# A change to a kernel

A Trainium2 kernel in raw Bass. Each change is traced through the code before it is run; then its result is given, and at the end why.

## The inputs

From the reference program:

~~~python
D_MODEL = 2048
BATCH = 1
SEQ = 256
DEPTH = 1
GRID_W = 64
CTX_LEN = 256
F32 = jnp.float32
N_BRANCH = 4
RMS_EPS = 1e-6
CONV_DIM = 512
CONV_WIDTH = 31
LN_EPS = 1e-5
SSD_HEADS = 12
SSD_HEAD_DIM = 64
SSD_DIM = SSD_HEADS * SSD_HEAD_DIM
SSD_GROUPS = 4
SSD_STATE = 128
SSD_CONV = 5
SSD_CHUNK = 128
SSD_XBC = SSD_DIM + 2 * SSD_GROUPS * SSD_STATE
SSD_IN = SSD_DIM + SSD_XBC + 2 * SSD_HEADS
FOURIER_GROUPS = 4
FOURIER_GROUP_DIM = 128
FOURIER_DIM = FOURIER_GROUPS * FOURIER_GROUP_DIM
RWKV_HEADS = 8
RWKV_HEAD_DIM = 64
RWKV_DIM = RWKV_HEADS * RWKV_HEAD_DIM
DECAY_LORA = 64
ICL_LORA = 64
GATE_LORA = 128
GN_EPS = 64e-5
RWKV_IN = 3 * RWKV_DIM + 2 * DECAY_LORA + ICL_LORA + GATE_LORA
RWKV_OFFSETS = [RWKV_DIM, 2 * RWKV_DIM, 3 * RWKV_DIM, 3 * RWKV_DIM + DECAY_LORA, 3 * RWKV_DIM + 2 * DECAY_LORA, 3 * RWKV_DIM + 2 * DECAY_LORA + ICL_LORA]
REC_IN = SSD_IN + RWKV_IN
IN_DIM = REC_IN + 2 * CONV_DIM + FOURIER_DIM + N_BRANCH * D_MODEL
D_FF = 4 * D_MODEL
def setup_inputs(seed=0):
    out = dict(first_inputs(seed))
    for name, value in second_inputs(seed + 1).items():
        if name != "x":
            out[name + "_2"] = value
    return out
def setup_inputs(seed=0):
    import zlib
    import numpy as np
    out = dict(_drawn_inputs(seed))
    spreads = {}
    factors = {'rwkv_k_k': 3.94,
     'b_ada_2': 8.0,
     'g_mix_2': 7.969,
     'b_f_2': 3.07,
     'pool_scale_2': 8.0,
     'lru_conv_b_2': 200.0,
     'lru_wa_2': 6.148,
     'lru_ba_2': 200.0,
     'lru_bi_2': 200.0,
     'lru_lambda_2': 2.819,
     'g_ffn_2': 7.356,
     'ffn_conv_b_2': 53.02}
    for name, (base, spread) in spreads.items():
        noise = np.random.default_rng([zlib.crc32(name.encode()), seed]).standard_normal(out[name].shape)
        drawn = base * np.exp(spread * noise) if base else spread * noise
        out[name] = __import__('jax').numpy.asarray(drawn.astype(out[name].dtype))
    for name, factor in factors.items():
        out[name] = (out[name] * factor).astype(out[name].dtype)
    return out
~~~

## The kernel

This version passes the check below. Parts that the changes do not touch are left out, as marked.

~~~python
from contextlib import ExitStack
import numpy as np
import concourse.bass as bass
from concourse import mybir
ALU = mybir.AluOpType
ACT = mybir.ActivationFunctionType
AX = mybir.AxisListType
F32 = mybir.dt.float32
F32R = mybir.dt.float32r
P = 128
D = 2048
T = 256
KT = D // P
TT = T // P
GRID_W = 64
ROWS = T // GRID_W
CONV, CONV_TAPS = 512, 31
SSD_H, SSD_P, SSD_G, SSD_N, SSD_TAPS = 12, 64, 4, 128, 5
SSD_DIM = SSD_H * SSD_P
SSD_XBC = SSD_DIM + 2 * SSD_G * SSD_N
SSD_IN = SSD_DIM + SSD_XBC + 2 * SSD_H
RW_H, RW_N, RW_DIM = 8, 64, 512
# ... lines 23 to 38 left out
CT = CONV // P
ST = SSD_DIM // P
FT = FFT // P
RT = RW_DIM // P
XT_TILES = SSD_XBC // P
SLOTS = 4
G_SLOTS = 2
UNIT = KT * P
PARTS2 = (16, 16, 12)
BO_K = CT + ST + FT + RT
def offsets(sizes):
    out, at = {}, 0
# ... lines 51 to 72 left out
SMALLS, SMALL_N = offsets([("w_aldt", KT * 88), ("w2", RW_DIM), ("a2", RW_DIM), ("g2", RW_DIM)])
SMALLS2, SMALL2_N = offsets([("wf", KT * AH), ("pool_w", 4 * P), ("lru_wa", 4 * P), ("lru_wi", 4 * P)])
def shape_constants():
# ... lines 76 to 92 left out
    for s in LEVELS:
        pair = (i // (2 * s) == t // (2 * s)) & (i // s != t // s)
# ... lines 95 to 109 left out
class Own:
    def __init__(self, eng, sem):
        self.eng, self.sem, self.n = eng, sem, 0
    def step(self, ins):
        ins.then_inc(self.sem, 1)
        self.n += 1
    def settle(self, back=0):
        if self.n > back:
            self.eng.wait_ge(self.sem, self.n - back)
class Banks:
    def __init__(self, full, free):
        self.full, self.free, self.used = full, free, [0] * len(full)
    def take(self, bank, n=1):
        first = self.used[bank]
        self.used[bank] += n
        return bank, first
def branch_kernel(nc, x_t, ctx_t, vecs, consts, smalls, smalls2, c_rows, mod_u, mod_r, ada_r, conv_u, ssd_u, rw_u, gate_u, bo_u, wo_u,
                  mlp_u, in2_u, out2_u, ffn_u, down2_u, out_t):
    ctx = ExitStack()
    with ctx:
        def sb(name, shape):
            return ctx.enter_context(nc.sbuf_tensor(name, shape, F32))
        def sem(name):
            return ctx.enter_context(nc.semaphore(name))
        def sb_and_parts(name, shape):
            with nc.sbuf_tensor(name, shape, F32) as plain:
                pass
# ... lines 137 to 143 stand in the diff
        rows_buf, c_row = rows4[:, 0:G_SLOTS, :], rows4[:, G_SLOTS:, :]
        g_acc = sb("g_acc", [P, G_SLOTS])
        csT = sb("csT", [P, KT, 2])
        modT = sb("modT", [P, 32, 2])
        modx = sb("modx", [P, 64])
        adaT = sb("adaT", [P, 96])
        coef = sb("coef", [P, 6 * KT])
        WORK = (nc.sbuf_bytes_remaining // 4) // 8 * 8 - 8
        work, work_parts = sb_and_parts("work", [P, WORK])
        ps = ctx.enter_context(nc.psum_tensor("ps", [P, 8, 512], F32))
# ... lines 154 to 156 left out
        def vec(name, a=0, b=None):
            o, n = VECS[name]
            return V[:, o + a:o + (n if b is None else b)]
        def eps(i):
            return kc("eps", i, i + 1)
        def w(at, n, **kw):
            v = work[:, at:at + n]
            assert at + n <= WORK, (at, n, WORK)
            if kw:
                names = list(kw)
                v = v.rearrange("p (" + " ".join(names) + " z) -> p " + " ".join(names) + " z", **kw)
            return v
# ... lines 169 to 173 left out
        W0 = BO_K * T
        w_ready = [sem(f"w_ready{s}") for s in range(SLOTS)]
        w_used = sem("w_used")
        bk = Banks([sem(f"bank_full{b}") for b in range(8)], [sem(f"bank_free{b}") for b in range(8)])
        pe_done = sem("pe_done")
        dve_done = sem("dve_done")
        act_done = sem("act_done")
        pool_done = sem("pool_done")
        vecs_in, x_in, consts_in, smalls_in = sem("vecs_in"), sem("x_in"), sem("consts_in"), sem("smalls_in")
        def full(eng, use):
            eng.wait_ge(bk.full[use[0]], use[1] + 1)
        def emptied(use, ins):
            ins.then_inc(bk.free[use[0]], 1)
        def evacuated(eng, use):
            eng.wait_ge(bk.free[use[0]], use[1] + 1)
        def acquire(pe, use, it=None, k=0):
            if it is not None:
                pe.wait_ge(bk.free[use[0]], it * k + use[1])
            elif use[1] > 0:
                pe.wait_ge(bk.free[use[0]], use[1])
        def unit_done(eng, u, it=0, k=0):
            eng.wait_ge(w_used, u + 1 + (it * k if k else 0))
        units = [0]
# ... lines 197 to 200 left out
        def slot(n):
            return ring[:, n % SLOTS, :]
        def fetch(sp, src, at, n, size=UNIT):
            def one(j, it, wait):
                u = at + j
                if wait:
                    sp.wait_ge(w_used, u - SLOTS + 1 + (4 * it if it is not None else 0))
                i = j if it is None else j + 4 * it
                sp.dma_start(slot(u)[:, 0:size], src[i][:, 0:size]).then_inc(w_ready[u % SLOTS], 16)
            first = 0
            if at < SLOTS:
                for j in range(SLOTS):
                    one(j, None, False)
                first = SLOTS
            if n - first >= 8:
                rounds = (n - first) // 4
# ... lines 217 to 222 left out
        def unit_ready(pe, u, it=0):
# ... lines 224 to 232 left out
        row_free, col_done = sem("row_free"), sem("col_done")
        c_row_in, c_row_sig, c_row_silu = (sem(n) for n in ("c_row_in", "c_row_sig", "c_row_silu"))
        ADA0 = 64
# ... lines 236 to 255 left out
        def column(dve, dst, bias, row, tile, k, it=None, step=0):
            j = tile % G_SLOTS
            off = it * step if it is not None else 0
            dve.wait_ge(rows_ready[j], off * 16 // G_SLOTS + 16 * (tile // G_SLOTS + 1) if it is None else
                        it * (16 * step // G_SLOTS) + 16 * (tile // G_SLOTS + 1))
            dve.wait_ge(col_done, off + tile + 1)
            dve.tensor_tensor_reduce(rows_buf[:, j, :], rows_buf[:, j, :], c_row[:, row, :], 1.0, 0.0, ALU.mult, ALU.add,
                                     g_acc[:, j:j + 1]).then_inc(row_free, 1)
            dve.wait_ge(row_free, off + tile + G_SLOTS + 1)
            dve.tensor_tensor(dst[:, bass.ds(off + k, 1)], g_acc[:, j:j + 1], bias[:, bass.ds(off + k, 1)], ALU.add).then_inc(col_done, 1)
# ... lines 266 to 273 left out
            def scalar(act, own):
                act.dma_start(V[:, :], vecs).then_inc(vecs_in, 16)
                act.dma_start(xT[:, :, :], x_t).then_inc(x_in, 16)
                act.dma_start(ctxT, ctx_t).then_inc(x_in, 16)
                act.dma_start(K[:, :], consts).then_inc(consts_in, 16)
                act.wait_ge(vecs_in, 16)
                act.activation(csT[:, :, :].rearrange("p k c -> p (k c)"), vec("c"), ACT.Sigmoid).then_inc(c_sig, 1)
            def vector(dve, own):
                dve.sem_inc(row_free, G_SLOTS)
                dve.sem_inc(col_done, G_SLOTS)
                dve.wait_ge(c_sig, 1)
                flat = csT[:, :, :].rearrange("p k c -> p (k c)")
                dve.tensor_tensor(flat, flat, vec("c"), ALU.mult).then_inc(c_silu, 1)
            def tensor(pe, own):
                pe.wait_ge(c_silu, 1)
                mod_pair(pe, None)
                with pe.Fori(1, 4) as it:
                    mod_pair(pe, it)
# ... lines 292 to 356 left out
        def gemm_pair(pe, u, rhs, outs, uses, it=None, k=0, step=0):
            for o in range(2):
                unit_ready(pe, u + o, it * (step // SLOTS) if it is not None else 0)
                if o < len(uses):
                    acquire(pe, uses[o], it, k)
                for kt in range(KT):
                    mm = pe.matmul(outs[o], wtile(u + o, kt), rhs(kt), start=kt == 0, stop=kt == KT - 1)
                mm.then_inc(w_used, 1)
        def main_rhs(kt):
# ... lines 366 to 368 left out
        def pair(b):
            return [ps[:, b, 0:T], ps[:, b, T:]]
# ... lines 371 to 387 left out
        conv_ready = sem("conv_ready")
        use_f1 = [bk.take(3 + g) for g in range(FT)]
        use_f2 = [bk.take(3 + g) for g in range(2)]
# ... lines 391 to 429 left out
            def scalar(act, own):
                for n in range(6):
                    unit_done(act, seg_cf + 2 * n + 1)
                    i = n % 2 * 2
                    dst, f = ((sgT, ACT.Sigmoid), (valT, ACT.Copy), (ufT, ACT.Copy))[n // 2]
                    emptied(cf_use[n], act.activation(flat(dst[:, i:i + 2, :]), ps[:, n % 2, :], f))
                for g in range(FT):
                    full(act, use_f1[g])
                    emptied(use_f1[g], act.activation(z1[:, g, :, :].rearrange("p l n -> p (l n)"), ps[:, 3 + g, :], ACT.Copy))
                for h in range(2):
                    full(act, use_f2[h])
                    emptied(use_f2[h], act.activation(flat(fftT[:, 2 * h:2 * h + 2, :]), ps[:, 3 + h, :], ACT.Copy))
# ... lines 442 to 698 left out
        xdd_ready, st_ready, m_ready, y_ready, yz_ready, ysq, ssd_ready = (sem(n) for n in (
# ... lines 700 to 702 left out
        class SsdScan:
# ... lines 704 to 778 left out
            def vector(dve, own):
# ... lines 780 to 784 left out
                for n in range(3):
# ... lines 786 to 793 left out
                    for d in range(2):
                        a = ORDER[d][n][0]
                        first = (0, 1)[d]
# ... lines 797 to 868 left out
        R0 = W0
# ... lines 870 to 872 left out
        G0 = R0 + 4608
# ... lines 874 to 886 left out
        y_tok = xflat[:, 3 * RT * T:].rearrange("p (a n) -> p a n", a=TT)
# ... lines 888 to 914 left out
        class RwIn:
# ... lines 916 to 1001 left out
            def vector(dve, own):
# ... lines 1003 to 1047 left out
                for j in range(RT):
                    rt = (rt_r, t1_r)[j % 2]
# ... lines 1050 to 1064 left out
        def d_mem(d):
# ... lines 1066 to 1069 left out
            free = WORK - SMALL_N + SMALLS["a2"][0]
# ... lines 1071 to 1075 left out
        ROUNDS = [(j, half) for j in range(RT) for half in (1, 0)]
# ... lines 1077 to 1079 left out
        rounds = []
        next_z = [aux() for _ in range(2)]
        for r, (j, half) in enumerate(ROUNDS):
# ... lines 1083 to 1126 left out
        class RwScan:
            def tensor(pe, own):
                pe.wait_ge(lora_ready, 1)
                def decays(r):
                    j, half = ROUNDS[r]
# ... lines 1132 to 1439 left out
            def gpsimd(pool, own):
                pool.wait_ge(consts_in, 16)
                for r, (j, half) in enumerate(ROUNDS):
                    u = rounds[r]
                    if r:
                        for d in range(2):
                            evacuated(pool, rounds[r - 1]["s"][-1][d])
# ... lines 1447 to 1452 left out
                        pool.tensor_tensor(Tt, Tt, ident_da(), ALU.add).then_inc(rsem["t_init"][h], 1)
                    for n, s in enumerate(LEVELS[2:]):
                        for h in range(2):
# ... lines 1456 to 1464 stand in the diff
                pe.wait_ge(gn_y, 1)
                for n in range(2 * TT):
                    a, q = n // 2, n % 2
                    use = use_gt[n]
                    acquire(pe, use)
# ... lines 1470 to 1476 stand in the diff
                            evacuated(dve, u["y"][h])
                y3 = y_tok.rearrange("p a (h n) -> p (a h) n", n=RW_N)
                sq3 = gsq.rearrange("p a (h n) -> p (a h) n", n=RW_N)
                s, m, v, rt = (gn[:, i].rearrange("p a h -> p (a h)") for i in range(4))
                own.step(dve.tensor_reduce(s, y3, AX.X, ALU.add))
                own.settle()
                own.step(dve.tensor_scalar(m, s, 1.0 / RW_N, None, ALU.mult))
                own.settle()
                own.step(dve.tensor_tensor(y3, y3, heads_bc(m, RW_N), ALU.subtract))
                own.settle()
# ... lines 1487 to 1506 stand in the diff
                    emptied(use_gt[n], act.activation(yT[:, 2 * q:2 * q + 2, blk4(a)],
                                                      ps[:, use_gt[n][0], 0:2 * P].rearrange("p (i t) -> p i t", i=2), ACT.Copy))
                for n in range(2 * TT):
                    evacuated(act, use_gt[n])
                for j in range(RT):
                    act.activation(yT[:, j, :], yT[:, j, :], ACT.Identity, bias=vec("rln_b", j, j + 1), scale=vec("rln_g", j, j + 1))\
# ... lines 1513 to 1605 stand in the diff
        nsq, nrs, nadd, hsc, hrd = (sem(n) for n in ("norm_squares", "norm_root", "x_added", "h2_scaled", "h2_ready"))
        norms, squares_done = [0], [0]
        NPAIR = KT // 2
        class Rms:
            def __init__(self, src, ready, squares=None, step=2):
                self.src, self.ready = src, ready
                self.squares = hT[:, :, 0:T] if squares is None else squares
                norms[0] += 1
                self.k = norms[0]
                self.step, self.first = step, squares_done[0]
                squares_done[0] += KT // step
                self.use = aux()
            def tensor(self, pe):
                acquire(pe, self.use)
                for kt in range(KT):
                    if kt % self.step == 0:
                        pe.wait_ge(nsq, self.first + kt // self.step + 1)
                    mm = pe.matmul(ps[:, self.use[0], 0:T], kc("ones"), self.squares[:, kt, :], start=kt == 0, stop=kt == KT - 1)
                mm.then_inc(bk.full[self.use[0]], 1)
            def scalar(self, act, squared=False):
                if not squared:
                    for n in range(NPAIR):
                        self.ready(act, n)
                        both = slice(2 * n, 2 * n + 2)
                        act.activation(self.squares[:, both, :], self.src[:, both, :], ACT.Square).then_inc(nsq, 1)
                full(act, self.use)
                emptied(self.use, act.activation(rtn, ps[:, self.use[0], 0:T], ACT.Sqrt, bias=eps(EPS_RMS), scale=1.0 / D))
            def vector(self, dve):
                evacuated(dve, self.use)
                dve.reciprocal(rtn, rtn).then_inc(nrs, 1)
                dve.wait_ge(nrs, self.k)
        def add_scaled(dve, own, src, col):
            for kt in range(KT + 1):
                if kt < KT:
                    own.step(dve.tensor_tensor(src[:, kt, :], src[:, kt, :], rtn, ALU.mult))
                if kt:
                    own.settle(1 if kt < KT else 0)
                    t = kt - 1
                    dve.scalar_tensor_tensor(xT[:, t, :], src[:, t, :], col[:, t:t + 1], xT[:, t, :], ALU.mult, ALU.add).then_inc(nadd, 1)
        def scale_split(dve, k, col, shift):
            lag = 2
            for n in range(KT + lag):
                if n < KT:
                    dve.scalar_tensor_tensor(hT[:, n, 0:T], xT[:, n, :], col[:, n:n + 1], rtn, ALU.mult, ALU.mult).then_inc(hsc, 1)
                if n >= lag:
                    t = n - lag
                    dve.wait_ge(hrd, k * KT + t + 1)
                    dve.scalar_tensor_tensor(h_low[:, t, :], hT[:, t, 0:T], shift[:, t:t + 1], h_high[:, t, :].bitcast(F32), ALU.add, ALU.subtract)\
                        .then_inc(x_split, 1)
        def shift_round(act, k, shift):
# ... lines 1656 to 1670 stand in the diff
                own.step(dve.tensor_copy(high[:, n:n + 4, :], x[:, n:n + 4, :]))
                own.settle()
                dve.tensor_tensor(low[:, n:n + 4, :], x[:, n:n + 4, :], high[:, n:n + 4, :].bitcast(F32), ALU.subtract).then_inc(x_split, 4)
        def unit_products(pe, u, use, x, off=0, it=None, k=0, kts=KT, split=None, ready=None):
            both, top, low_half = x
            b = use[0]
            pe.wait_ge(w_split, off + (u - SPLIT0 + 1))
            acquire(pe, use, it, k)
            for kt in range(kts):
# ... lines 1680 to 1683 left out
                columns = slice(kt * P, (kt + 1) * P)
                high, low = w_high[:, u % SLOTS, columns], ring_parts[:, u % SLOTS, columns]
                if kt == 0:
                    pe.matmul(ps[:, b, :], high, both(kt), start=True, stop=False)
# ... lines 1688 to 1691 left out
            mm.then_inc(w_used, 1)
        FIRST, SECOND = slice(0, T), slice(T, 2 * T)
        h_low, h_high = hT_parts[:, :, 0:T], hT_parts[:, :, T:]
# ... lines 1695 to 1702 left out
        def small_out(act, u, b, dst, half, half_out, off=0):
            unit_done(act, u, off, 1)
            act.activation(dst, ps[:, b:b + 1, half], ACT.Copy).then_inc(half_out, 1)
        def large_add(dve, n, b, dst, half, half_out):
            dve.wait_ge(half_out, n)
            dve.tensor_tensor(dst, dst, ps[:, b:b + 1, half], ALU.add).then_inc(bk.free[b], 1)
        def width_done(eng, use):
            for b in range(2):
                eng.wait_ge(bk.free[b], use[b][1] + KT // 2)
        seg_wo = segment(KT)
        use_wo = [bk.take(b, KT // 2) for b in range(2)]
        yT1 = w(W0, KT * T, a=KT)
        sq1 = w(W0 + KT * T, KT * T, a=KT)
        rms_y1 = Rms(yT1, None, sq1, 1)
        rms_x1 = Rms(xT[:, :, :], lambda e, n: e.wait_ge(nadd, 2 * n + 2))
        smallw2 = w(WORK - T - SMALL2_N, SMALL2_N)
        smalls2_in, wo_half = sem("smalls2_in"), sem("wo_half")
# ... lines 1720 to 1726 stand in the diff
                rms_y1.tensor(pe)
                rms_x1.tensor(pe)
            def scalar(act, own):
                act.wait_ge(col_done, G_SLOTS + ADA0 + 96)
                for n in range(AHEAD_ACT):
                    round_unit(act, seg_wo + n)
                with act.Fori(0, KT // 4) as it:
                    for j in range(4):
                        small_out(act, seg_wo + j, j % 2, yT1[:, bass.ds(it * 4 + j, 1), :], SECOND, wo_half, it * 4)
                        act.wait_ge(bk.free[j % 2], it * 2 + (use_wo[j % 2][1] + j // 2 + 1))
                        act.activation(sq1[:, bass.ds(it * 4 + j, 1), :], yT1[:, bass.ds(it * 4 + j, 1), :], ACT.Square).then_inc(nsq, 1)
                        round_unit(act, seg_wo + j + AHEAD_ACT, it * 4)
                rms_y1.scalar(act, squared=True)
# ... lines 1740 to 1755 stand in the diff
        QUARTERS = KF // KT
        seg_mlp = segment(QUARTERS * 2 * KT)
        use_mlp = [bk.take(b, QUARTERS * KT) for b in range(2)]
        act_parts = work_parts[:, 0:2 * KT * T].rearrange("p (a t) -> p a t", a=KT)
# ... lines 1760 to 1762 left out
        up_half, sqr_done, act_split, act_hi, y2_part = (sem(n) for n in ("up_half", "sqr_done", "act_split", "act_hi", "y2_part"))
        rms_y2 = Rms(yT2, lambda e, n: [e.wait_ge(bk.free[b], use_mlp[b][1] + QUARTERS * KT - KT // 2 + n + 1) for b in range(2)])
        def add_down(dve, n, b, y, part):
            dve.tensor_tensor(y, y, ps[:, b:b + 1, FIRST], ALU.add).then_inc(part, 1)
            dve.wait_ge(part, n)
            dve.tensor_tensor(y, y, ps[:, b:b + 1, SECOND], ALU.add).then_inc(bk.free[b], 1)
        class Mlp:
            def sync(sp):
                fetch(sp, mlp_u, seg_mlp, QUARTERS * 2 * KT)
            def tensor(pe, own):
                with pe.Fori(0, QUARTERS) as q:
                    for n in range(2 * KT):
                        def hidden_ready(kt):
                            if n == KT and kt in (0, KT - 2, KT - 1):
                                pe.wait_ge(act_split, q * KT + (2 + (KT - 2 if kt == 0 else kt + 1)))
                        x = low_then_high(hT_parts) if n < KT else low_then_high(act_parts)
                        unit_products(pe, seg_mlp + n, (n % 2, use_mlp[n % 2][1] + n // 2), x, q * (2 * KT), q, KT,
                                      split=KT if n == 0 else None, ready=hidden_ready)
                rms_y2.tensor(pe)
            def scalar(act, own):
                act.wait_ge(nadd, KT)
                with act.Fori(0, QUARTERS) as q:
                    for n in range(2 * KT):
                        if n < KT:
                            act.wait_ge(act_split, q * KT + (n + 1))
                            small_out(act, seg_mlp + n, n % 2, rl[:, n % 2:n % 2 + 1, :], FIRST, up_half, q * (2 * KT))
                            act.wait_ge(sqr_done, q * KT + (n + 1))
                            act.activation(act_high[:, n:n + 1, :], rl[:, n % 2:n % 2 + 1, :], ACT.Copy).then_inc(act_hi, 1)
                        round_unit(act, seg_mlp + n + AHEAD_ACT, q * (2 * KT))
                rms_y2.scalar(act)
            def vector(dve, own):
# ... lines 1794 to 1796 left out
                dve.sem_inc(act_split, 2)
                with dve.Fori(0, QUARTERS) as q:
                    for n in range(2 * KT):
# ... lines 1800 to 1802 left out
                        if n < KT:
                            r = rl[:, b:b + 1, :]
                            large_add(dve, q * KT + (n + 1), b, r, SECOND, up_half)
                            dve.wait_ge(bk.free[b], q * KT + (use_mlp[b][1] + n // 2 + 1))
                            dve.scalar_tensor_tensor(r, r, 0.0, r, ALU.max, ALU.mult).then_inc(sqr_done, 1)
                            dve.wait_ge(act_hi, q * KT + (n + 1))
                            dve.tensor_tensor(act_low[:, n:n + 1, :], r, act_high[:, n:n + 1, :].bitcast(F32), ALU.subtract).then_inc(act_split, 1)
# ... lines 1810 to 1819 left out
        in2_half = sem("in2_half")
# ... lines 1821 to 1823 left out
        rms_x2 = Rms(xT[:, :, :], lambda e, n: e.wait_ge(nadd, KT + 2 * n + 2))
# ... lines 1825 to 1844 left out
            def scalar(act, own):
                rms_x2.scalar(act)
                shift_round(act, 1, adaT[:, 0:KT])
                with act.Fori(0, 9) as it:
                    for j in range(4):
                        small_out(act, seg_in2 + j, j % 2, u2[:, bass.ds(it * 4 + j, 1), :], FIRST, in2_half, it * 4)
                        round_unit(act, seg_in2 + j + AHEAD_ACT, it * 4)
            def vector(dve, own):
                own.step(dve.scalar_tensor_tensor(gmix, adaT[:, KT:2 * KT], 1.0, vec("g_mix"), ALU.add, ALU.mult))
                own.step(dve.scalar_tensor_tensor(gffn, adaT[:, 4 * KT:5 * KT], 1.0, vec("g_ffn"), ALU.add, ALU.mult))
                own.settle()
                rms_x2.vector(dve)
                scale_split(dve, 1, gmix, adaT[:, 0:KT])
                with dve.Fori(0, 9) as it:
                    for j in range(4):
                        rest_unit(dve, seg_in2 + j + AHEAD_DVE, it * 4)
                        large_add(dve, it * 4 + (j + 1), j % 2, u2[:, bass.ds(it * 4 + j, 1), :], SECOND, in2_half)
# ... lines 1862 to 2130 left out
        y3 = w(0, KT * T, a=KT)
        rms_x3 = Rms(xT[:, :, :], lambda e, n: e.wait_ge(nadd, 2 * KT + 2 * n + 2))
# ... lines 2133 to 2147 left out
        out2_half, gate_half, upr_half, gpad_zero, gconv, gsilu, gmul, ghi, gact, gtap, y4_part, out_done = (sem(n) for n in (
            "out2_half", "gate_half", "upr_half", "gpad_zero", "gconv", "gsilu", "gmul", "ghi", "gact", "gtap", "y4_part", "out_done"))
        rms_x4 = Rms(xT[:, :, :], lambda e, n: e.wait_ge(nadd, 3 * KT + 2 * n + 2))
        taps2 = vec("ffn_cw").rearrange("p (a k) -> p a k", k=FFN_TAPS)
        class Ffn2:
            def sync(sp):
                fetch(sp, out2_u, seg_out2, KT)
                first = 0
                for n, tiles in enumerate(PARTS2):
                    fetch(sp, ffn_u[2 * first:2 * (first + tiles)], seg_ffn[n], 2 * tiles)
                    fetch(sp, down2_u[KT * n:KT * (n + 1)], seg_dn[n], KT, size=tiles * P)
                    first += tiles
# ... lines 2160 to 2166 stand in the diff
                done = 2
                for n, tiles in enumerate(PARTS2):
                    with pe.Fori(0, tiles // 2) as it:
# ... lines 2170 to 2176 left out
                    with pe.Fori(0, KT // 4) as it:
                        for j in range(4):
                            unit_products(pe, seg_dn[n] + j, (j % 2, use_dn[n][j % 2][1] + j // 2), low_then_high(act_parts), it * 4, it, 2, kts=tiles,
                                          ready=hidden_ready if j == 0 else None)
                rms_x4.tensor(pe)
            def scalar(act, own):
# ... lines 2183 to 2189 left out
                first = 0
                for n, tiles in enumerate(PARTS2):
                    def hidden(it, begin=False, end=False):
                        for r in range(2):
# ... lines 2194 to 2198 left out
                            if not (begin and r == 0):
                                act.wait_ge(gmul, at)
                                act.activation(act_high[:, bass.ds(it * 2 + (r - 1), 1), :], gcv[:, 1 - r:2 - r, :], ACT.Copy).then_inc(ghi, 1)
# ... lines 2202 to 2209 left out
                    act.wait_ge(gmul, first + tiles)
                    act.activation(act_high[:, tiles - 1:tiles, :], gcv[:, 1:2, :], ACT.Copy).then_inc(ghi, 1)
# ... lines 2212 to 2219 left out
            def vector(dve, own):
# ... lines 2221 to 2231 left out
                for kt in range(KT):
                    dve.scalar_tensor_tensor(xT[:, kt, :], y3[:, kt, :], adaT[:, 2 * KT + kt:2 * KT + kt + 1], xT[:, kt, :], ALU.mult, ALU.add).then_inc(nadd, 1)
                own.step(dve.memset(gpad.rearrange("p r t -> p (r t)"), 0.0))
                own.settle()
                dve.sem_inc(gpad_zero, 1)
# ... lines 2237 to 2239 left out
                dve.sem_inc(gact, 2)
                dve.wait_ge(nadd, 3 * KT)
                own.settle()
                first = 0
                for n, tiles in enumerate(PARTS2):
# ... lines 2245 to 2252 left out
                    def hidden(it, begin=False, end=False):
                        for r in range(2):
# ... lines 2255 to 2260 left out
                            dve.wait_ge(bk.free[0], it * 2 + (use_ffn[n][0][1] + r + 1))
# ... lines 2262 to 2283 left out
                    if n:
                        for b in range(2):
                            dve.wait_ge(bk.free[b], use_dn[n - 1][b][1] + KT // 2)
# ... lines 2287 to 2297 left out
                for kt in range(KT):
                    dve.scalar_tensor_tensor(xT[:, kt, :], y4[:, kt, :], adaT[:, 5 * KT + kt:5 * KT + kt + 1], xT[:, kt, :], ALU.mult, ALU.add).then_inc(nadd, 1)
                rms_x4.vector(dve)
                for kt in range(KT):
                    dve.scalar_tensor_tensor(y3[:, kt, :], xT[:, kt, :], vec("final_g", kt, kt + 1), rtn, ALU.mult, ALU.mult).then_inc(out_done, 1)
        with nc.Block() as block:
# ... lines 2304 to 2315 left out
            def _(pe):
                own = Own(pe, pe_done)
                Mod.tensor(pe, own)
                Norm0.tensor(pe, own)
                ConvFft.tensor(pe, own)
                SsdIn.tensor(pe, own)
# ... lines 2322 to 2328 stand in the diff
                In2.tensor(pe, own)
                Mix2.tensor(pe, own)
                Ffn2.tensor(pe, own)
            @block.scalar
            def _(act):
# ... lines 2334 to 2336 left out
                ConvFft.scalar(act, own)
                ConvFft.scalar_norm(act, own)
                SsdIn.scalar(act, own)
# ... lines 2340 to 2346 stand in the diff
                In2.scalar(act, own)
                Mix2.scalar(act, own)
                Ffn2.scalar(act, own)
            @block.vector
            def _(dve):
# ... lines 2352 to 2354 left out
                ConvFft.vector(dve, own)
                ConvFft.vector_norm(dve, own)
                SsdIn.vector(dve, own)
# ... lines 2358 to 2364 stand in the diff
                In2.vector(dve, own)
                Mix2.vector(dve, own)
                Ffn2.vector(dve, own)
# ... lines 2368 to 2386 left out
def lay_out(i):
# ... lines 2388 to 2429 left out
        at, n = SMALLS[name]
# ... lines 2431 to 2436 left out
    gates = w_in[:, gt:].reshape(D, 4, KT // 2, 2 * P).transpose(0, 2, 1, 3).reshape(D, -1)
# ... lines 2438 to 2441 left out
    first = 0
# ... lines 2443 to 2445 left out
    return dict(
        x_t=tokens_last(i["x"]), ctx_t=tokens_last(i["ctx"]), vecs=vecs, consts=shape_constants(), smalls=smalls, smalls2=smalls2,
# ... lines 2448 to 2452 left out
        gate_u=by_units(gates), bo_u=by_units(bo, 2 * P), wo_u=by_units(i["w_o"][0]), mlp_u=mlp,
# ... lines 2454 to 2466 left out
~~~

## The check

Each version is built for the chip and then run in the instruction-level simulator with its race detector on. The run must end, and the outputs must be finite and agree with the reference within bounds. A version can fail by a data race, a semaphore race, a deadlock, NaN or inf, wrong values, a read of memory that it has not written, or a refusal by the build. The simulator fills memory that was never written with NaN and refuses most reads of bytes that still belong to an earlier tile.

## Change 1, to the kernel above

~~~diff
--- before.py
+++ after.py
@@ -137,7 +137,7 @@
             return plain, ctx.enter_context(nc.sbuf_tensor(name + "_parts", shape, F32R))
         ring, ring_parts = sb_and_parts("ring", [P, SLOTS, UNIT])
         hT, hT_parts = sb_and_parts("hT", [P, KT, 2 * T])
-        xT = sb("xT", [P, KT, T])
+        xT, xT_parts = sb_and_parts("xT", [P, KT, T])
         K = sb("K", [P, CONST_N])
         V = sb("V", [P, VEC_N])
         rows4, w_high = sb_and_parts("rows4", [P, SLOTS, UNIT])
@@ -1456,9 +1456,10 @@
                             full(pool, u["lev"][n][0][h])
                             pool.tensor_tensor(da(BIG[h][4]), da(BIG[h][0]), mask_da(f"lev{s}_"), ALU.mult).then_inc(rsem["q_ready"][h], 1)
         use_gt = [aux() for _ in range(2 * TT)]
-        gn = w(G0, 4 * TT * RW_H).rearrange("p (i a h) -> p i a h", i=4, a=TT)
-        gsq = w(G0 + 64, TT * RW_DIM, a=TT)
-        yT = w(G0 + 64 + TT * RW_DIM, RT * T, a=RT)
+        GN0 = R0 + 2048
+        gn = w(GN0, 4 * TT * RW_H).rearrange("p (i a h) -> p i a h", i=4, a=TT)
+        gsq = w(GN0 + 64, TT * RW_DIM, a=TT)
+        yT = w(GN0 + 64 + TT * RW_DIM, RT * T, a=RT)
         gn_sq, gn_rt, gn_y, yt_aff, rw_ready = (sem(n) for n in ("gn_sq", "gn_rt", "gn_y", "yt_aff", "rw_ready"))
         class RwOut:
             def tensor(pe, own):
@@ -1470,7 +1471,7 @@
                     for i in range(2):
                         mm = pe.transpose(ps[:, use[0], blk4(i)], y_tok[:, a, blk4(2 * q + i)], kc("ident"))
                     mm.then_inc(bk.full[use[0]], 1)
-            def vector(dve, own):
+            def vector_sums(dve, own):
                 for h in range(2):
                     for u in rounds:
                         if u["y"]:
@@ -1487,20 +1488,25 @@
                 own.step(dve.tensor_tensor(sq3, y3, y3, ALU.mult))
                 own.settle()
                 dve.tensor_reduce(v, sq3, AX.X, ALU.add).then_inc(gn_sq, 1)
+            def vector_scaled(dve, own):
+                y3 = y_tok.rearrange("p a (h n) -> p (a h) n", n=RW_N)
+                rt = gn[:, 3].rearrange("p a h -> p (a h)")
                 dve.wait_ge(gn_rt, 1)
                 own.step(dve.reciprocal(rt, rt))
                 own.settle()
                 dve.tensor_tensor(y3, y3, heads_bc(rt, RW_N), ALU.mult).then_inc(gn_y, 1)
+            def vector_out(dve, own):
                 for j in range(RT):
                     dve.wait_ge(yt_aff, j + 1)
                     own.step(dve.tensor_tensor(yT[:, j, :], yT[:, j, :], bonusT[:, j, :], ALU.add))
                     own.settle()
                     dve.tensor_tensor(rwT[:, j, :].rearrange("p (r w) -> p w r", r=ROWS), yT[:, j, :].rearrange("p (w r) -> p w r", r=ROWS),
                                       gT[:, j, :].rearrange("p (w r) -> p w r", r=ROWS), ALU.mult).then_inc(rw_ready, 1)
-            def scalar(act, own):
+            def scalar_root(act, own):
                 v, rt = (gn[:, i].rearrange("p a h -> p (a h)") for i in (2, 3))
                 act.wait_ge(gn_sq, 1)
                 act.activation(rt, v, ACT.Sqrt, bias=eps(EPS_GN), scale=1.0 / RW_N).then_inc(gn_rt, 1)
+            def scalar_out(act, own):
                 for n in range(2 * TT):
                     a, q = n // 2, n % 2
                     full(act, use_gt[n])
@@ -1513,93 +1519,153 @@
                         .then_inc(yt_aff, 1)
         PAIRS2 = KT // 2
         seg_merge = segment(8 * PAIRS2)
-        bo_buf = [w(W0 + n * BO_K * 2 * P, BO_K * 2 * P, k=BO_K) for n in range(2)]
-        gates = [w(W0 + 2 * BO_K * 2 * P + n * 8 * T, 8 * T, b=4) for n in range(2)]
+        MERGE_END = seg_merge + 8 * PAIRS2
+        bo_buf = w(W0, BO_K * 2 * P, k=BO_K)
+        gates = w(W0 + BO_K * 2 * P, 8 * T, b=4)
+        M0 = W0 + BO_K * 2 * P + 8 * T
+        m_all = w(M0, KT * T, a=KT)
+        H0 = M0 + KT * T
+        assert H0 + UNIT <= WORK
         use_gate = [bk.take(b, 2 * PAIRS2) for b in range(2)]
         use_bo = [bk.take(3 + b, PAIRS2) for b in range(4)]
-        bo_ready = [sem(f"bo_ready{n}") for n in range(2)]
+        bo_ready = sem("bo_ready")
         merged = sem("merged")
         BRANCHES = ((convT, CT), (ssdT, ST), (fftT, FT), (rwT, RT))
+        h_hi, h_split, x_again = sem("h_hi"), sem("h_split"), sem("x_again")
+        def merge_unit(p, b, o=0):
+            return seg_merge + 8 * p + 2 * b + o
+        def gate_use(p, b):
+            return b % 2, use_gate[b % 2][1] + 2 * p + b // 2
+        def unit_high(u):
+            if u >= MERGE_END:
+                return w_high[:, u % SLOTS, :]
+            if u % SLOTS == 2:
+                return w_high[:, 2, :]
+            if u % SLOTS == 3:
+                return work_parts[:, H0:H0 + UNIT]
+            i = u % SLOTS
+            if u < seg_merge + SLOTS:
+                return work_parts[:, M0 + i * UNIT:M0 + (i + 1) * UNIT]
+            half = KT // 2
+            return xT_parts[:, i * half:(i + 1) * half, :].rearrange("p k t -> p (k t)")
         class Merge:
             def sync(sp):
-                def a_pair(jj, it, first):
+                for p in range(PAIRS2):
                     for b in range(4):
                         for o in range(2):
-                            n = 2 * (4 * jj + b) + o
-                            u = seg_merge + n
-                            sp.wait_ge(w_used, it * 16 + (u - SLOTS + 1))
-                            sp.dma_start(slot(u), gate_u[it * 16 + n]).then_inc(w_ready[u % SLOTS], 16)
+                            u = merge_unit(p, b, o)
+                            sp.wait_ge(w_used, u - SLOTS + 1)
+                            sp.dma_start(slot(u), gate_u[u - seg_merge]).then_inc(w_ready[u % SLOTS], 16)
                         if b == 1:
-                            if first:
+                            if p:
+                                sp.wait_ge(bk.full[6], use_bo[3][1] + p)
+                            else:
                                 sp.wait_ge(rw_ready, RT)
-                                if jj == 0:
-                                    sp.dma_start(xT[:, :, :], x_t).then_inc(x_in, 16)
-                            else:
-                                sp.wait_ge(bk.full[6], it * 2 + (use_bo[3][1] + jj - 1))
-                            sp.dma_start(bo_buf[jj].rearrange("p k n -> p (k n)"), bo_u[it * 2 + jj]).then_inc(bo_ready[jj], 16)
-                a_pair(0, 0, True)
-                a_pair(1, 0, True)
-                with sp.Fori(1, PAIRS2 // 2) as it:
-                    for jj in range(2):
-                        a_pair(jj, it, False)
+                            sp.dma_start(bo_buf.rearrange("p k n -> p (k n)"), bo_u[p]).then_inc(bo_ready, 16)
             def tensor(pe, own):
-                with pe.Fori(0, PAIRS2 // 2) as it:
-                    for jj in range(2):
-                        for b in range(4):
-                            n = 4 * jj + b
-                            gemm_pair(pe, seg_merge + 2 * n, main_rhs, pair(n % 2), [(n % 2, use_gate[n % 2][1] + n // 2)], it=it, k=4, step=16)
-                        if jj == 0:
-                            pe.wait_ge(conv_ready, CT)
-                            evacuated(pe, use_f2[1])
-                            pe.wait_ge(ssd_ready, ST)
-                            pe.wait_ge(rw_ready, RT)
-                        pe.wait_ge(bo_ready[jj], it * 16 + 16)
-                        at = 0
-                        for b, (src, kts) in enumerate(BRANCHES):
-                            acquire(pe, (3 + b, use_bo[b][1] + jj), it, 2)
-                            for o in range(2):
-                                for kt in range(kts):
-                                    mm = pe.matmul(ps[:, 3 + b, o * T:(o + 1) * T], bo_buf[jj][:, at + kt, o * P:(o + 1) * P], src[:, kt, :],
-                                                   start=kt == 0, stop=kt == kts - 1)
-                            mm.then_inc(bk.full[3 + b], 1)
-                            at += kts
+                for p in range(PAIRS2):
+                    for b in range(4):
+                        use = gate_use(p, b)
+                        acquire(pe, use)
+                        for o in range(2):
+                            u = merge_unit(p, b, o)
+                            pe.wait_ge(w_split, u - SPLIT0 + 1)
+                            for kt in range(KT):
+                                if u == seg_merge and kt % 4 == 0:
+                                    pe.wait_ge(h_split, kt // 4 + 1)
+                                columns = slice(kt * P, (kt + 1) * P)
+                                high, low = unit_high(u)[:, columns], ring_parts[:, u % SLOTS, columns]
+                                out = ps[:, use[0], o * T:(o + 1) * T]
+                                pe.matmul(out, high, h_high[:, kt, :], start=kt == 0, stop=False)
+                                pe.matmul(out, high, h_low[:, kt, :], start=False, stop=False)
+                                mm = pe.matmul(out, low, h_high[:, kt, :], start=False, stop=kt == KT - 1)
+                            mm.then_inc(w_used, 1)
+                        if p == 0 and b == 0:
+                            RwOut.tensor(pe, own)
+                    if p == 0:
+                        pe.wait_ge(conv_ready, CT)
+                        evacuated(pe, use_f2[1])
+                        pe.wait_ge(ssd_ready, ST)
+                        pe.wait_ge(rw_ready, RT)
+                    pe.wait_ge(bo_ready, p * 16 + 16)
+                    at = 0
+                    for b, (src, kts) in enumerate(BRANCHES):
+                        use = (3 + b, use_bo[b][1] + p)
+                        acquire(pe, use)
+                        for o in range(2):
+                            for kt in range(kts):
+                                mm = pe.matmul(ps[:, 3 + b, o * T:(o + 1) * T], bo_buf[:, at + kt, o * P:(o + 1) * P], src[:, kt, :],
+                                               start=kt == 0, stop=kt == kts - 1)
+                        mm.then_inc(bk.full[3 + b], 1)
+                        at += kts
             def scalar(act, own):
-                act.wait_ge(rw_ready, RT)
-                with act.Fori(0, PAIRS2 // 2) as it:
-                    for jj in range(2):
-                        act.wait_ge(merged, it * 2 + (jj + 1))
-                        for b in range(4):
-                            n = 4 * jj + b
-                            unit_done(act, seg_merge + 2 * n + 1, it, 16)
-                            act.activation(gates[jj][:, b, :], ps[:, n % 2, :], ACT.Sigmoid).then_inc(bk.free[n % 2], 1)
+                for h in range(2):
+                    evacuated(act, rounds[-1]["y"][h])
+                round_unit(act, seg_merge)
+                for n in range(0, KT, 4):
+                    act.activation(h_high[:, n:n + 4, :], hT[:, n:n + 4, 0:T], ACT.Copy).then_inc(h_hi, 1)
+                for n in range(1, AHEAD_ACT):
+                    round_unit(act, seg_merge + n)
+                RwOut.scalar_root(act, own)
+                for p in range(PAIRS2):
+                    act.wait_ge(merged, p)
+                    for b in range(4):
+                        for o in range(2):
+                            u = merge_unit(p, b, o)
+                            if u == seg_merge + 1:
+                                continue
+                            if u + AHEAD_ACT < MERGE_END:
+                                round_unit(act, u + AHEAD_ACT)
+                        unit_done(act, merge_unit(p, b, 1))
+                        emptied(gate_use(p, b), act.activation(gates[:, b, :], ps[:, b % 2, :], ACT.Sigmoid))
+                        if p == 0 and b == 0:
+                            RwOut.scalar_out(act, own)
+                            act.wait_ge(rw_ready, RT)
+                            round_unit(act, seg_merge + 1 + AHEAD_ACT)
             def gpsimd(pool, own):
                 fetch_rows(pool, ada_r, ADA0, 96)
+                pool.wait_ge(w_used, MERGE_END)
+                pool.dma_start(xT[:, :, :], x_t).then_inc(x_again, 16)
             def vector(dve, own):
-                dve.sem_inc(merged, 2)
-                with dve.Fori(0, PAIRS2 // 2) as it:
-                    for jj in range(2):
-                        for n in range(12):
-                            column(dve, adaT, vec("ada_b"), 1, ADA0 + 12 * jj + n, 12 * jj + n, it, 24)
-                        for b in range(2):
-                            dve.wait_ge(bk.free[b], it * 4 + (use_gate[b][1] + 2 * jj + 2))
-                        for b in range(4):
-                            dve.wait_ge(bk.full[3 + b], it * 2 + (use_bo[b][1] + jj + 1))
-                            g = gates[jj][:, b, :]
-                            dve.tensor_tensor(g, g, ps[:, 3 + b, :], ALU.mult).then_inc(bk.free[3 + b], 1)
-                        for b in range(4):
-                            dve.wait_ge(bk.free[3 + b], it * 2 + (use_bo[b][1] + jj + 1))
-                        g = gates[jj].rearrange("p b (o t) -> p b o t", o=2)
-                        dve.tensor_tensor(g[:, 0], g[:, 0], g[:, 1], ALU.add).then_inc(merge_sum, 1)
-                        dve.wait_ge(merge_sum, it * 4 + (2 * jj + 1))
-                        dve.tensor_tensor(g[:, 0], g[:, 0], g[:, 2], ALU.add).then_inc(merge_sum, 1)
-                        dve.wait_ge(merge_sum, it * 4 + (2 * jj + 2))
-                        dve.tensor_tensor(m_pairs[:, it * 2 + jj], g[:, 0], g[:, 3], ALU.add).then_inc(merged, 1)
-                dve.wait_ge(col_done, G_SLOTS + ADA0 + 96)
+                RwOut.vector_sums(dve, own)
+                rest_unit(dve, seg_merge)
+                for n in range(0, KT, 4):
+                    dve.wait_ge(h_hi, n // 4 + 1)
+                    dve.tensor_tensor(h_low[:, n:n + 4, :], hT[:, n:n + 4, 0:T], h_high[:, n:n + 4, :].bitcast(F32), ALU.subtract).then_inc(h_split, 1)
+                for n in range(1, AHEAD_DVE):
+                    rest_unit(dve, seg_merge + n)
+                RwOut.vector_scaled(dve, own)
+                m_pairs = m_all.rearrange("p (j o) t -> p j o t", o=2)
+                for p in range(PAIRS2):
+                    for b in range(4):
+                        for o in range(2):
+                            u = merge_unit(p, b, o) + AHEAD_DVE
+                            if u == seg_merge + 1 + AHEAD_ACT:
+                                RwOut.vector_out(dve, own)
+                            if u < MERGE_END:
+                                rest_unit(dve, u)
+                            for n in range(2 - o):
+                                i = 12 * p + 3 * b + 2 * o + n
+                                column(dve, adaT, vec("ada_b"), 1, ADA0 + i, i)
+                    for b in range(4):
+                        use = (3 + b, use_bo[b][1] + p)
+                        full(dve, use)
+                        if b < 2:
+                            evacuated(dve, gate_use(p, 2 + b))
+                        g = gates[:, b, :]
+                        emptied(use, dve.tensor_tensor(g, g, ps[:, 3 + b, :], ALU.mult))
+                    for b in range(4):
+                        evacuated(dve, (3 + b, use_bo[b][1] + p))
+                    g = gates.rearrange("p b (o t) -> p b o t", o=2)
+                    dve.tensor_tensor(g[:, 0], g[:, 0], g[:, 1], ALU.add).then_inc(merge_sum, 1)
+                    dve.wait_ge(merge_sum, 2 * p + 1)
+                    dve.tensor_tensor(g[:, 0], g[:, 0], g[:, 2], ALU.add).then_inc(merge_sum, 1)
+                    dve.wait_ge(merge_sum, 2 * p + 2)
+                    dve.tensor_tensor(m_pairs[:, p], g[:, 0], g[:, 3], ALU.add).then_inc(merged, 1)
                 own.step(dve.tensor_tensor(gn1, modx[:, 0:KT], vec("norm_g", KT, 2 * KT), ALU.mult))
                 own.step(dve.scalar_tensor_tensor(gsc2, modx[:, 2 * KT:3 * KT], 1.0, vec("norm_g", 2 * KT, 3 * KT), ALU.add, ALU.mult))
                 own.step(dve.tensor_tensor(gn3, modx[:, 3 * KT:4 * KT], vec("norm_g", 3 * KT, 4 * KT), ALU.mult))
                 own.settle()
-        m_pairs = hT[:, :, T:].rearrange("p (j o) t -> p j o t", o=2)
         merge_sum = sem("merge_sum")
         gn1, gsc2, gn3 = coef[:, 2 * KT:3 * KT], coef[:, 3 * KT:4 * KT], coef[:, 4 * KT:5 * KT]
         rtn = w(WORK - T, T)
@@ -1656,15 +1722,15 @@
             for kt in range(KT):
                 act.wait_ge(hsc, k * KT + kt + 1)
                 act.activation(h_high[:, kt, :], hT[:, kt, 0:T], ACT.Identity, bias=shift[:, kt:kt + 1]).then_inc(hrd, 1)
-        SPLIT0 = units[0]
+        SPLIT0 = seg_merge
         hi_done, w_split, x_split = sem("hi_done"), sem("w_split"), sem("x_split")
         AHEAD_ACT, AHEAD_DVE = 3, 2
         def round_unit(act, u, off=0, size=UNIT):
             act.wait_ge(w_ready[u % SLOTS], 16 * (u // SLOTS + 1) + off * (16 // SLOTS))
-            act.activation(w_high[:, u % SLOTS, 0:size], slot(u)[:, 0:size], ACT.Copy).then_inc(hi_done, 1)
+            act.activation(unit_high(u)[:, 0:size], slot(u)[:, 0:size], ACT.Copy).then_inc(hi_done, 1)
         def rest_unit(dve, u, off=0, size=UNIT):
             dve.wait_ge(hi_done, off + (u - SPLIT0 + 1))
-            dve.tensor_tensor(ring_parts[:, u % SLOTS, 0:size], slot(u)[:, 0:size], w_high[:, u % SLOTS, 0:size].bitcast(F32), ALU.subtract)\
+            dve.tensor_tensor(ring_parts[:, u % SLOTS, 0:size], slot(u)[:, 0:size], unit_high(u)[:, 0:size].bitcast(F32), ALU.subtract)\
                 .then_inc(w_split, 1)
         def split_x(dve, own, x, high, low):
             for n in range(0, KT, 4):
@@ -1720,7 +1786,7 @@
         class Mix:
             def sync(sp):
                 fetch(sp, wo_u, seg_wo, KT)
-                sp.wait_ge(merged, 2 + PAIRS2)
+                sp.wait_ge(merged, PAIRS2)
                 sp.dma_start(smallw2, smalls2).then_inc(smalls2_in, 16)
             def tensor(pe, own):
                 to_width(pe, seg_wo, use_wo, high_then_low(hT_parts), 0)
@@ -1740,16 +1806,16 @@
                 rms_x1.scalar(act)
                 shift_round(act, 0, modx[:, KT:2 * KT])
             def vector(dve, own):
-                dve.wait_ge(merged, 2 + PAIRS2)
+                dve.wait_ge(merged, PAIRS2)
                 for n in range(AHEAD_DVE):
                     rest_unit(dve, seg_wo + n)
-                split_x(dve, own, hT[:, :, T:], h_low, h_high)
+                split_x(dve, own, m_all, h_low, h_high)
                 with dve.Fori(0, KT // 4) as it:
                     for j in range(4):
                         rest_unit(dve, seg_wo + j + AHEAD_DVE, it * 4)
                         large_add(dve, it * 4 + (j + 1), j % 2, yT1[:, bass.ds(it * 4 + j, 1), :], FIRST, wo_half)
                 rms_y1.vector(dve)
-                dve.wait_ge(x_in, 48)
+                dve.wait_ge(x_again, 16)
                 add_scaled(dve, own, yT1, gn1)
                 rms_x1.vector(dve)
                 scale_split(dve, 0, gsc2, modx[:, KT:2 * KT])
@@ -2160,7 +2226,7 @@
                 for n in range(0, KT, 4):
                     sp.wait_ge(out_done, n + 4)
                     sp.dma_start(out_t[:, n:n + 4, :], y3[:, n:n + 4, :]).then_inc(x_in, 16)
-                sp.wait_ge(x_in, 48 + KT // 4 * 16)
+                sp.wait_ge(x_in, 32 + KT // 4 * 16)
             def tensor(pe, own):
                 to_width(pe, seg_out2, use_out2, high_then_low(hT_parts), 3 * KT)
                 rms_x3.tensor(pe)
@@ -2322,7 +2388,6 @@
                 SsdScan.tensor(pe, own)
                 RwIn.tensor(pe, own)
                 RwScan.tensor(pe, own)
-                RwOut.tensor(pe, own)
                 Merge.tensor(pe, own)
                 Mix.tensor(pe, own)
                 Mlp.tensor(pe, own)
@@ -2340,7 +2405,6 @@
                 SsdScan.scalar(act, own)
                 RwIn.scalar(act, own)
                 RwScan.scalar(act, own)
-                RwOut.scalar(act, own)
                 Merge.scalar(act, own)
                 Mix.scalar(act, own)
                 Mlp.scalar(act, own)
@@ -2358,7 +2422,6 @@
                 SsdScan.vector(dve, own)
                 RwIn.vector(dve, own)
                 RwScan.vector(dve, own)
-                RwOut.vector(dve, own)
                 Merge.vector(dve, own)
                 Mix.vector(dve, own)
                 Mlp.vector(dve, own)
~~~

### Trace

1. The hunks in order.
- `xT` gains an F32R alias, `xT_parts`.
- The group-norm scratch moves from `G0` to `GN0 = R0 + 2048`.
- `RwOut` is cut into sums, scaled, out, root and out parts.
- `Merge` gets one `bo_buf`, one `gates`, `m_all` in `work`, the selector `unit_high`, three products per gate tile, and plain Python loops. New semaphores: `h_hi`, `h_split`, `x_again`.
- `SPLIT0` becomes `seg_merge`.
- `round_unit` and `rest_unit` use `unit_high`.
- `Mix` waits on `merged` 8 instead of 10, splits `m_all`, and waits on `x_again`.
- The last `x_in` wait drops from 48+64 to 32+64.
- The three `RwOut` calls leave the engine bodies.

2. Layout in `work`, in words: W0 = 18*256 = 4608.
- `bo_buf` 4608..9216, `gates` 9216..11264, `m_all` 11264..15360, slot-3 high 15360..17408.
- The old code had two `bo_buf` and two `gates`, ending at 4608+9216+4096 = 17920. `w()` asserts that this is at most WORK, so the new assert holds.
- Scratch: `gn` 6656..6720, `gsq` 6720..7744, `yT` 7744..8768. All of it is inside `bo_buf`, whose first load follows `sp.wait_ge(rw_ready, RT)`. That closes the overlap.

3. Do gates overwrite live RWKV data? The first sigmoid writes 9216..9728 before `scalar_out`. The old `gn` sat exactly at 9216, which explains the move. The places of `bonusT` and `gT` are left out, and so are other scan buffers. Nothing printed puts them above 9216 or in `hT[:, :, T:]`.

4. High-part buffers.
- Slots 0 and 1 use 11264..15360 for the first four units.
- Afterwards they use `xT` words 0..2048 and 2048..4096. `y_tok` is words 3072..4096.
- Can unit 5 (relative to `seg_merge`) destroy `y_tok`? ScalarE rounds 0,1,2, then 3. It skips the o=1 rounding, does sigmoid 0, then `RwOut.scalar_out` (which waits for the transposes), then `act.wait_ge(rw_ready, RT)`, then unit 4, and unit 5 later. Closed.
- `m_all[0:512]` is written at the end of p=0, after units 0 and 1 have been used.
- Slot 2 uses `rows4` slot 2, which is `c_row` row 0. The columns running in Merge use row 1, `rows4` slot 3, and `rows_buf` slots 0 and 1. Slot-3 high therefore lives in `work`. The row-0 columns are in left-out lines.

5. Reuse of a high buffer: unit u is rounded after `w_ready`, and its load waited for `w_used` at u-3, so unit u-4 has been consumed. `rest_unit` waits for `hi_done` before overwriting the ring slot in place. Roundings are 0,1,2,3,4,5,...,63, each once and in order, so `hi_done` and `w_split` count to 64. With SPLIT0 = seg_merge, unit `seg_wo` expects 65. Consistent.

6. First-trip deadlock walk.
- SP loads 0..3, then waits for `rw_ready`.
- VectorE: sums, rest 0, h split, rest 1, scaled. `gn_rt` comes from ScalarE after units 0,1,2 are rounded, and all of those are loaded.
- PE does units 0 and 1 with `w_split` 2, then transposes after `gn_y`.
- VectorE then does rest 2 and rest 3 (ScalarE rounds 3 before sigmoid 0) and reaches `vector_out` at u=4. ScalarE supplies `yt_aff` after sigmoid 0.
- `rw_ready` reaches 4, SP loads `bo_buf` and unit 4, ScalarE rounds 4, VectorE rests it. No cycle.

7. Turn from p=0 to p=1.
- ScalarE at b=3 rounds 9 and 10; 10 needs unit 6 used, whose rest was done at b=2.
- VectorE needs rests 8 and 9 before its merge; both are rounded.
- SP loads 8..11, then waits for bank 6 `full` at base+1, given by the p=0 branch products.
- ScalarE rounds 11 only after `merged` 1, and PE meanwhile has 8 and 9 ready.
- In the last pair, rounding stops at 63 and rests stop there too.

8. Operand `h`: ScalarE writes `h_high` from `hT[:, :, 0:T]` in four chunks; VectorE waits `h_hi` n//4+1 and writes `h_low` in place; PE waits `h_split` kt//4+1 during unit 0. Each byte is written under its F32R name before the read. ScalarE begins after the last round's `y` is evacuated. Whether any scan reader of `hT[:, :, T:]` or the `work` pieces outlives that wait is in left-out lines.

9. PSUM: one gate bank holds two halves. The second half's `start` clears `has_written` bits over the bank, but the first half's group has ended; the Trainium skill's PSUM page says that data is kept and only bits clear. ScalarE reads after both halves, through `unit_done`. VectorE waits for gate uses 2 and 3, which cover 0 and 1 on the same banks. Each bank takes 16 uses, as reserved. The banks behind `aux()` are left out.

10. Columns: i = 12p+3b+2o+n gives 0..95 once each, in order. Is the removed `col_done` wait missed? VectorE itself waits only up to 160. Mix.scalar waits 162 before rounding `seg_wo`, and VectorE waits on that `hi_done` before any `adaT` read. That also protects `rows4` slots 0, 1 and 3 when Mix takes them.

11. `x` reload: Pool waits `w_used` MERGE_END, so the last high reads from `xT` have ended. PE matmuls complete in order by the TensorE page. VectorE's first later access to `xT` follows `x_again` 16. `x_in` is 32 from the two starting loads, plus 4*16 for outputs, matching the new 32+64.

12. `m_all` in Mix: `sq1` is 8704..12800 and overlaps it, but its writes follow a completed `seg_wo` unit, which needs every split chunk. The `smalls2` DMA starts behind SP's `wo_u` loads and `merged` 8; the last of those loads waits for a completed `seg_wo` unit, so `split_x` has read `m_all` by then. Does it overlap in place? It starts at WORK-256-SMALL2_N, with SMALL2_N = 16*AH+1536. With WORK at least 17920, overlap needs AH above 48. AH is left out; as a head count that is unlikely. Nothing printed makes it fail.

13. Weighing. Counts, slots and the interleave all close. The riskiest new access is the high parts of units 4 and 5 in `xT` over the scan's operands and `y_tok`, closed by `act.wait_ge(rw_ready, RT)`. What remains is hidden lifetimes (scan buffers against the early ScalarE writes), which would show as a data race. The forecast is a pass.

Verdict before the run: it passes the check (chance of passing: 72 in 100).

### Result

The version passed the check.

## Why change 1 passed

A near version failed with a data race:

~~~text
RaceCondition: Single-core race (core 0)
WRITE(xT) without proper synchronization with prior op READ(xT_parts) which is DVE instruction #1664, but this WRITE is only synchronized with DVE instructions through #1660. The current op is SDMA packets on HWDGE queue of SP (qSPDynamicHW) engines 0,1,2,3,4,5,6,7,8,9,10,11,12,13,14,15 (#150 on engine 0).
Prior Instruction I-17762 : DVE TensorTensor wait:S[hi_done]>=63 out=[dt.float32r@ring_parts_set:[[8192, 128], [1, 2048]]] in=[dt.float32@ring_set:[[8192, 128], [1, 2048]], dt.float32@xT_parts_set:[[4096, 128], [1, 2048]]] op=AluOpType.subtract  update:S[w_split]++1
[cut]
~~~

From that version to this one:

~~~diff
--- before.py
+++ after.py
@@ -1532,5 +1532,5 @@
         merged = sem("merged")
         BRANCHES = ((convT, CT), (ssdT, ST), (fftT, FT), (rwT, RT))
-        h_hi, h_split = sem("h_hi"), sem("h_split")
+        h_hi, h_split, x_again = sem("h_hi"), sem("h_split"), sem("x_again")
         def merge_unit(p, b, o=0):
             return seg_merge + 8 * p + 2 * b + o
@@ -1563,7 +1563,4 @@
                                 sp.wait_ge(rw_ready, RT)
                             sp.dma_start(bo_buf.rearrange("p k n -> p (k n)"), bo_u[p]).then_inc(bo_ready, 16)
-                sp.wait_ge(w_used, MERGE_END - SLOTS + 2)
-                sp.wait_ge(w_used, MERGE_END - 2)
-                sp.dma_start(xT[:, :, :], x_t).then_inc(x_in, 16)
             def tensor(pe, own):
                 for p in range(PAIRS2):
@@ -1628,4 +1625,6 @@
             def gpsimd(pool, own):
                 fetch_rows(pool, ada_r, ADA0, 96)
+                pool.wait_ge(w_used, MERGE_END)
+                pool.dma_start(xT[:, :, :], x_t).then_inc(x_again, 16)
             def vector(dve, own):
                 RwOut.vector_sums(dve, own)
@@ -1817,5 +1816,5 @@
                         large_add(dve, it * 4 + (j + 1), j % 2, yT1[:, bass.ds(it * 4 + j, 1), :], FIRST, wo_half)
                 rms_y1.vector(dve)
-                dve.wait_ge(x_in, 48)
+                dve.wait_ge(x_again, 16)
                 add_scaled(dve, own, yT1, gn1)
                 rms_x1.vector(dve)
@@ -2228,5 +2227,5 @@
                     sp.wait_ge(out_done, n + 4)
                     sp.dma_start(out_t[:, n:n + 4, :], y3[:, n:n + 4, :]).then_inc(x_in, 16)
-                sp.wait_ge(x_in, 48 + KT // 4 * 16)
+                sp.wait_ge(x_in, 32 + KT // 4 * 16)
             def tensor(pe, own):
                 to_width(pe, seg_out2, use_out2, high_then_low(hT_parts), 3 * KT)
~~~

The easiest break is the reload of `x_t` into `xT`, because `unit_high` now keeps the slot 0 and 1 high parts in `xT_parts`. PE reads them in its products and VectorE reads them in `rest_unit`. The rule comes from the code: the reload may start only after the last merge unit held there is consumed.

The near version issued it from SP after `sp.wait_ge(w_used, MERGE_END - 2)`. That covers relative units 0 to 61. The message names the VectorE subtract that waits `hi_done` >= 63. Since that wait is `u - SPLIT0 + 1`, it is relative unit 62, and it reads `xT_parts`. So unit 62 sits in slot 0 or 1, and nothing held the DMA behind its rest. The MERGE_END - 2 bound would suffice only if the last two units used slots 2 and 3.

This version has `pool.wait_ge(w_used, MERGE_END)`. The last increment needs all 64 units split, since PE waits `w_split` before each unit. VectorE's reads, ScalarE's writes and PE's own reads therefore all precede the reload. On the other side, `dve.wait_ge(x_again, 16)` holds `add_scaled` until the data has landed; the Trainium skill's DMA page says only the full 16 means that.

On a chip. No chip run of this version is shown, and a pass in the simulator leaves that open.

The trace in hindsight. The forecast was right. Step 11 decided it: it names the `w_used` MERGE_END wait and `x_again` 16. Steps 4 and 13 map relative units to slots wrongly. Step 13's "high parts of units 4 and 5 in `xT`" is false: the message puts relative unit 62 in slot 0 or 1, so relative unit 4 is in slot 2 or 3, never in `xT`. Step 4's unit 5 cannot reach `y_tok` either: those words lie in slot 1's half of `xT`, first written by relative unit 7 or 6, which ScalarE rounds after the same `rw_ready` wait. Step 4 also ties `m_all[0:512]` to units 0 and 1. That they are used by then is true, but the buffer below is slot 0's, whose first merge unit is relative unit 2 or 1. Both are used within p=0, so its closure stands. The pass settles, for the simulator, the doubts of steps 3, 4, 8 and 9, which rested on left-out lines: scan lifetimes, `aux()` banks and row-0 columns.

To carry over. When a refilled tensor has been lent as per-slot scratch, find from the segment's start modulo the slot count which last unit uses it, and make the refill wait for that unit's final reader, helper engines included.
